# Two-layer transformer trunk with gated convolution, forget-gated attention and cross-attention

A Trainium2 kernel in Tile, and a series of changes to it. Each change is traced through the code, then its result is given.

The residual is held as eight tiles `x[j]` of 128 features by 512 tokens, each token multiplied by a factor that `scale.d` records, while `scale.eps` holds `EPS` times that factor squared. Each of the two layers runs a half-step gated FFN, a mixer of gated convolution and causal attention, cross-attention to a memory, and a second half-step FFN; the last one ends in `leave`, which normalises and stores the output. Matmul operands are split into a high and a low float32r part, and `mm3` accumulates three products per pair in one of eight PSUM tiles. `Weights` loads weight blocks ahead into the `big` pool and splits them into `whi` and `wlo` units, two ahead of use. ScalarE and VectorE do the splits and elementwise work, GpSimd does the `pow` and the softmax scaling, and the dependencies recorded on each tile order the engines.

## The inputs

The reference program's inputs, by name, type and shape:

~~~text
x: float32 [1, 512, 1024]
mem: float32 [1, 256, 1024]
g_ffn1: float32 [2, 1024]
w_ffn1_gu: float32 [2, 1024, 5632]
w_ffn1_down: float32 [2, 2816, 1024]
g_mix: float32 [2, 1024]
w_mix_in: float32 [2, 1024, 3080]
w_conv: float32 [2, 3, 512]
b_f: float32 [2, 8]
g_conv_out: float32 [2, 512]
g_att_out: float32 [2, 512]
w_mix_out: float32 [2, 1024, 1024]
g_xattn: float32 [2, 1024]
g_mem: float32 [2, 1024]
w_xq: float32 [2, 1024, 1024]
w_xkv: float32 [2, 1024, 2048]
w_xo: float32 [2, 1024, 1024]
g_ffn2: float32 [2, 1024]
w_ffn2_gu: float32 [2, 1024, 5632]
w_ffn2_down: float32 [2, 2816, 1024]
g_final: float32 [1024]
~~~

## The kernel

This version passes the check below. Parts that the changes do not touch are left out, as marked.

~~~python
from contextlib import ExitStack
import concourse.bass as bass
import concourse.tile as tile
from concourse import mybir
from concourse._compat import with_exitstack
F32 = mybir.dt.float32
F32R = mybir.dt.float32r
AF = mybir.ActivationFunctionType
ALU = mybir.AluOpType
AX = mybir.AxisListType
PSUM = bass.MemoryType.PSUM
P = 128
D = 1024
S = 512
NM = 256
DEPTH = 2
DFF = 2816
KD = D // P
CW = 512
NT = S // P
NH = 8
NXH = 4
EPS = 1e-6
CHUNKS = (256, 512, 512, 512, 512, 512)
C_ID, C_ONE, C_MASK, C_COEF = 0, 128, 256, 768
N_COEF = 12
N_CONST = C_COEF + N_COEF
BIG_BUFS = 12
UNIT_BUFS = 3
AHEAD = 2
T_BUFS = 56
class Weights:
    def __init__(self, nc, big_pool, unit_pool):
        self.nc, self.big_pool, self.unit_pool = nc, big_pool, unit_pool
        self.raws, self.units, self.limits = [], [], []
        self.loaded = self.freed = self.split = self.taken = 0
        self.tiles, self.ready = {}, {}
        self.limit, self.slow = 0, 0
    def big(self, shape, dt=F32):
        return self.big_pool.tile(
            list(shape), dt, name="big", tag="big", padded_shape=[P, 1024 // shape[2] , shape[2]]
        )
    def raw(self, w, k0, nk, *cols):
        limit = self.limit
        if self.slow:
            self.slow -= 1
            limit = min(limit, self.limits[-1])
        self.limits.append(limit)
        self.raws.append((w, k0, nk, cols))
        return len(self.raws) - 1
    def unit(self, r, pre=None, after=None, keep=False):
        self.units.append((r, pre, after or (lambda: self.free(r)), keep))
    def block(self, w, k0, nk, *cols):
        self.unit(self.raw(w, k0, nk, *cols))
    def quads(self, w, c0, n):
        r, tmp = {}, {}
        def raw(q, h):
            r[q, h] = self.raw(w, 2 * h + (4 if q[0] == "2" else 0), 2, (c0 + (DFF if q[1] == "2" else 0), n))
        def tt(out, a, b, op):
            self.nc.vector.tensor_tensor(out=out, in0=a, in1=b, op=op)
            return out
        def block(q, h):
            return self.tiles[r[q, h]]
        def keep():
            pass
        def t3(h):
            tmp[h] = self.big((P, 2, n))
            return tt(tmp[h], block("22", h), block("12", h), ALU.subtract)
        def t2(h):
            return tt(tmp[h], tmp[h], block("11", h), ALU.add)
        def t1(h):
            return tt(block("11", h), block("12", h), block("11", h), ALU.subtract)
        def t4(h):
            return tt(block("21", h), block("21", h), tmp.pop(h), ALU.subtract)
        def freeing(*qs):
            return lambda: [self.free(r[q]) for q in qs]
# ... lines 77 to 97 left out
    def free(self, r):
        del self.tiles[r]
        self.freed += 1
        self.load()
    def load(self, most=None):
        while self.loaded < len(self.raws) and self.loaded - self.freed < self.limits[self.loaded]:
            if most is not None and self.loaded >= most:
                break
            w, k0, nk, cols = self.raws[self.loaded]
# ... lines 107 to 116 left out
    def prefetch(self, n=AHEAD):
        while self.split < len(self.units) and self.split < self.taken + n:
            r, pre, after, keep = self.units[self.split]
            src = pre() if pre else self.tiles[r]
            if keep:
                hi, lo = (self.big(src.shape, F32R) for _ in range(2))
            else:
                k, m = src.shape[1:]
                hi, lo = (
                    self.unit_pool.tile([P, k, m], F32R, name=e, tag=e, padded_shape=[P, 1024 // m, m])
                    for e in ("whi", "wlo")
                )
            self.nc.scalar.copy(out=hi, in_=src)
            self.nc.vector.tensor_tensor(out=lo, in0=src, in1=hi.bitcast(F32), op=ALU.subtract)
            self.ready[self.split] = (hi, lo)
            self.split += 1
            after()
    def take(self):
        self.prefetch(1)
        u = self.ready.pop(self.taken)
        self.taken += 1
        self.prefetch()
        return u
@with_exitstack
def trunk(ctx, tc, a, consts, out):
    nc = tc.nc
    cpool = ctx.enter_context(tc.tile_pool(name="cpool", bufs=1))
    big_pool = ctx.enter_context(tc.tile_pool(name="big", bufs=BIG_BUFS))
    unit_pool = ctx.enter_context(tc.tile_pool(name="unit", bufs=UNIT_BUFS))
    tpool = ctx.enter_context(tc.tile_pool(name="t", bufs=T_BUFS))
    spool = ctx.enter_context(tc.tile_pool(name="small", bufs=8))
    pspool = ctx.enter_context(tc.tile_pool(name="ps", bufs=8, space=PSUM))
    def T(dt=F32, shape=(P, 512)):
        return tpool.tile(list(shape), dt, name="t", tag="t")
    def SM(n):
        return spool.tile([P, n], F32, name="s", tag="s", padded_shape=[P, 8])
    def PS():
        return pspool.tile([P, 512], F32, name="ps", tag="ps")
    mm = nc.tensor.matmul
    def mm3(ps, lhs, rhs, first, last):
        pairs = ((lhs[0], rhs[0]), (lhs[0], rhs[1]), (lhs[1], rhs[0]))
        for i, (x, y) in enumerate(pairs):
            mm(ps, x, y, start=first and i == 0, stop=last and i == 2)
    def split(src, shape=(P, 512), n=None):
        hi, lo = T(F32R, shape), T(F32R, shape)
        h, l = (hi, lo) if n is None else (hi[:, :n], lo[:, :n])
        nc.scalar.copy(out=h, in_=src)
        nc.vector.tensor_tensor(out=l, in0=src, in1=h.bitcast(F32), op=ALU.subtract)
        return hi, lo
    def split_scaled(src, col, shape=(P, 512), hi=None, lo=None):
        if hi is None:
            hi, lo = T(F32R, shape), T(F32R, shape)
        nc.scalar.activation(out=hi, in_=src, func=AF.Copy, scale=col)
        nc.vector.scalar_tensor_tensor(
            out=lo, in0=src, scalar=col, in1=hi.bitcast(F32), op0=ALU.mult, op1=ALU.subtract
        )
        return hi, lo
    cst = cpool.tile([P, N_CONST], F32, name="cst")
# ... lines 175 to 177 left out
    def coef(i, n=1):
        return cst[:, C_COEF + i : C_COEF + i + n]
    warm = cpool.tile([1, 1], F32, name="warm")
    nc.vector.memset(warm, 0.0)
    nc.scalar.activation(out=warm, in_=warm, func=AF.Silu)
    names = ("g_ffn1", "g_mix", "g_xattn", "g_mem", "g_ffn2")
    grow = cpool.tile([P, P], F32, name="grow")
    nc.vector.memset(grow, 0.0)
    gcol = cpool.tile([P, P], F32, name="gcol")
    grow1 = cpool.tile([16, P], F32, name="grow1")
    nc.scalar.dma_start(out=grow1, in_=a["g_ffn1"].rearrange("l (j p) -> (l j) p", p=P))
    bf_row = cpool.tile([1, DEPTH * NH], F32, name="bf_row")
    def load_small():
# ... lines 191 to 205 left out
        nc.sync.dma_start(out=cst[:, C_MASK:], in_=consts[:, C_MASK:])
    xin = {}
    for t in range(NT):
        xin[t] = big_pool.tile([P, D], F32, name="big", tag="big")
        nc.sync.dma_start(out=xin[t], in_=a["x"][0, t * P : (t + 1) * P, :])
    W = Weights(nc, big_pool, unit_pool)
    for l in range(DEPTH):
        for which in (1, 2):
# ... lines 214 to 235 left out
            for op, c, i in ffn_plan():
# ... lines 237 to 239 left out
                elif op == "product":
                    if c not in product:
                        product[c] = W.quads(gu, c0, CHUNKS[c])
                    product[c](i)
# ... lines 244 to 268 left out
    def gain(n, l, j):
        return gcol[:, 16 * names.index(n) + 8 * l + j :][:, :1]
    def col(i):
        return gcol[:, i : i + 1]
    bf_rep = cpool.tile([1, DEPTH, 8, NH, 2], F32, name="bf_rep")
    bf_v = bf_row.rearrange("o (l h) -> o l h", l=DEPTH)
    bf_col = cpool.tile([P, DEPTH], F32, name="bf_col")
    mhalf = cpool.tile([P, NT], F32, name="mhalf")
    nc.vector.memset(mhalf, -0.5)
    class Scale:
        def __init__(self):
            self.d, self.eps = (cpool.tile([P, NT], F32, name=e) for e in ("d", "eps"))
        def set(self):
            nc.vector.scalar_tensor_tensor(
                out=self.eps, in0=self.d, scalar=EPS, in1=self.d, op0=ALU.mult, op1=ALU.mult
            )
        def change(self, norm):
            for j in range(KD):
                nc.vector.tensor_mul(out=x[j], in0=x[j], in1=norm.rb)
            nc.vector.tensor_mul(out=self.d, in0=self.d, in1=norm.r)
            self.set()
    scale = Scale()
    def rsqrt_mean(out, v, width, eps=None):
        if eps is None:
            nc.vector.tensor_scalar(
                out=v, in0=v, scalar1=1.0 / width, scalar2=EPS, op0=ALU.mult, op1=ALU.add
            )
        else:
            nc.vector.scalar_tensor_tensor(
                out=v, in0=v, scalar=1.0 / width, in1=eps, op0=ALU.mult, op1=ALU.add
            )
        nc.gpsimd.tensor_tensor(out=out, in0=v, in1=mhalf[:, : v.shape[1]], op=ALU.pow)
    class Norm:
        def __init__(self, width):
            self.width, self.acc = width, None
        def add(self, src):
            sq = T()
            nc.scalar.activation(out=sq, in_=src, func=AF.Square)
            if self.acc is None:
                self.acc = sq
            else:
                nc.vector.tensor_add(out=self.acc, in0=self.acc, in1=sq)
        def column(self):
            ps = PS()
            for t in range(NT):
                nc.tensor.transpose(
                    ps[:, t * P : (t + 1) * P], self.acc[:, t * P : (t + 1) * P], ident
                )
            v = SM(NT)
            nc.vector.tensor_reduce(
                out=v, in_=ps.rearrange("p (t f) -> p t f", t=NT), axis=AX.X, op=ALU.add
            )
            self.r = SM(NT)
            rsqrt_mean(self.r, v, self.width, scale.eps if self.width == D else None)
            if self.width != D:
                nc.vector.tensor_mul(out=self.r, in0=self.r, in1=scale.d)
            self.acc = None
        def spread(self):
            ps = PS()
            for t in range(NT):
                nc.tensor.transpose(
                    ps[:, t * P : (t + 1) * P], self.r[:, t : t + 1].broadcast_to([P, P]), ident
                )
            self.rb = T()
            nc.scalar.copy(out=self.rb, in_=ps)
    class Normed:
        def __init__(self, g):
            self.g, self.norm, self.h = g, Norm(D), [None] * KD
        def add(self, j):
            self.h[j] = split_scaled(x[j], self.g(j))
            self.norm.add(x[j])
    def normed(n, l):
        return Normed(lambda j: gain(n, l, j))
    def project(ps, w, h, c0=0, ks=None, nk=KD, first=None, last=None, n=512):
        ks = range(nk) if ks is None else ks
        for k in ks:
            mm3(
                ps[:, :n], [u[:, k, c0 : c0 + P] for u in w], [u[:, :n] for u in h[k]],
                first=(k == 0) if first is None else first and k == ks[0],
                last=(k == nk - 1) if last is None else last and k == ks[-1],
            )
    class FfnNormed:
        def __init__(self, g, normed=False):
            self.g, self.norm, self.r, self.rd = g, None if normed else Norm(D), None, scale.d
            self.f, self.h, self.s, self.made = {}, {}, {}, {}
        def add(self, j):
            f = self.f[j] = T()
            nc.scalar.activation(out=f, in_=x[j], func=AF.Copy, scale=self.g(j))
            self.h[j] = split(f)
            if self.norm:
                self.norm.add(x[j])
        def column(self):
            if self.norm:
                self.norm.column()
                self.r, self.rd = self.norm.r, SM(NT)
                nc.vector.tensor_mul(out=self.rd, in0=self.r, in1=scale.d)
        def silu(self, g, src, t):
            r = self.r[:, t : t + 1] if self.r is not None else 1.0
            nc.scalar.activation(out=g, in_=src, func=AF.Silu, scale=r)
        def times(self, g, src, t):
            nc.vector.scalar_tensor_tensor(
                out=g, in0=src, scalar=self.rd[:, t : t + 1], in1=g, op0=ALU.mult, op1=ALU.mult
            )
        def part(self, i, k):
            if i in (1, 2, 4):
                half = slice(256, 512) if i == 4 else slice(0, 256)
                return [e[:, half] for e in self.h[k if i == 1 else k + 4]]
            return [e[:, k % 2, :] for e in self.made[i, k // 2]]
        def prepare(self, i):
            for k in range(4):
                a, b = self.f[k], self.f.get(k + 4)
                if i == 7:
                    s = self.s[k] = T()
                    o = s[:, :256]
                    nc.vector.tensor_sub(out=o, in0=a[:, :256], in1=a[:, 256:])
                elif i == 6:
                    s = self.s[k]
                    o = s[:, 256:]
                    nc.vector.tensor_add(out=s[:, :256], in0=a[:, 256:], in1=b[:, 256:])
                    nc.vector.tensor_sub(out=o, in0=s[:, :256], in1=a[:, :256])
                elif i == 5:
# ... lines 390 to 399 left out
    def ffn_normed(n, l, normed=False):
        return FfnNormed(lambda j: gain(n, l, j), normed)
    def swiglu_half(n, after=None, early=None):
# ... lines 403 to 442 left out
        def plain(i):
            if not i:
                banks.extend(PS() for _ in range(NT))
            w = W.take()
# ... lines 447 to 464 left out
        def turn(c):
            g = [act.pop((c, t)) for t in range(NT)]
            turned[c] = []
            for f in range(CHUNKS[c] // P):
                ps = PS()
                for t in range(NT):
                    nc.tensor.transpose(ps[:, t * P : (t + 1) * P], g[t][:, f * P : (f + 1) * P], ident)
                turned[c].append(split(ps))
        def down(c, i):
            nk = CHUNKS[c] // P
            w = W.take()
            for e in range(2):
# ... lines 477 to 479 left out
                nc.vector.scalar_tensor_tensor(
                    out=x[j], in0=ps, scalar=0.5, in1=x[j], op0=ALU.mult, op1=ALU.add
                )
                if c == len(CHUNKS) - 1:
                    after.add(j)
            if i == 3:
                del turned[c]
        def leave(c):
            xs, gfin = {}, [T(), T()]
            for h in range(2):
                g = a["g_final"][h * 512 : (h + 1) * 512].rearrange("(o d) -> o d", o=1)
                nc.sync.dma_start(out=gfin[h], in_=g.broadcast_to([P, 512]))
            for h in range(2):
                for t in range(NT):
                    ps = PS()
                    for j in range(4):
                        nc.tensor.transpose(
                            ps[:, j * P : (j + 1) * P], x[4 * h + j][:, t * P : (t + 1) * P], ident
                        )
                    xs[t, h] = T()
                    nc.scalar.copy(out=xs[t, h], in_=ps)
            turn(c)
            w = [W.take() for _ in range(4)]
            for t in range(NT):
                ss, v, r = SM(2), SM(1), SM(1)
                for h in range(2):
                    ps, o = PS(), xs[t, h]
                    for k in range(4):
                        mm3(
                            ps, [e[:, t * P : (t + 1) * P] for e in turned[c][k]],
                            [e[:, k % 2, :] for e in w[2 * h + k // 2]], k == 0, k == 3,
                        )
                    nc.vector.scalar_tensor_tensor(
                        out=o, in0=ps, scalar=0.5, in1=o, op0=ALU.mult, op1=ALU.add
                    )
                    sq = T()
                    nc.scalar.activation(out=sq, in_=o, func=AF.Square, accum_out=ss[:, h : h + 1])
                nc.vector.tensor_add(out=v, in0=ss[:, 0:1], in1=ss[:, 1:2])
                rsqrt_mean(r, v, D, scale.eps[:, t : t + 1])
                for h in range(2):
                    o = xs.pop((t, h))
                    nc.vector.scalar_tensor_tensor(
                        out=o, in0=o, scalar=r, in1=gfin[h],
                        op0=ALU.mult, op1=ALU.mult,
                    )
                    nc.sync.dma_start(
                        out=out[0, t * P : (t + 1) * P, h * 512 : (h + 1) * 512], in_=o
                    )
        for op, c, i in ffn_plan():
            if after is None and c == len(CHUNKS) - 1 and op != "product":
                if op == "turn":
                    leave(c)
                continue
            if op == "plain":
                plain(i)
            elif op == "product":
                product(c, i)
            elif op == "turn":
                turn(c)
                if early and c == 2:
                    small()
            else:
                down(c, i)
        n.h.clear()
        n.made.clear()
    class Conv:
        def __init__(self, l, n):
            self.l, self.n, self.norm, self.y = l, n, Norm(CW), []
            self.rb2 = T()
            nc.scalar.activation(out=self.rb2, in_=n.norm.rb, func=AF.Square)
        def step(self, kind, i):
            ps = PS()
# ... lines 552 to 557 left out
            if kind == "zb":
                nc.vector.tensor_mul(out=t, in0=ps, in1=self.n.norm.rb)
                nc.vector.tensor_mul(out=t, in0=t, in1=self.u)
                self.norm.add(t)
                self.y.append(t)
                return
            nc.vector.tensor_mul(out=t, in0=ps, in1=self.c)
            self.u = o = T()
            tap = [col(104 + 12 * self.l + 4 * k + i) for k in range(3)]
            nc.scalar.activation(out=o, in_=t, func=AF.Copy, scale=tap[2])
            for s, w in ((1, tap[1]), (2, tap[0])):
                nc.vector.scalar_tensor_tensor(
                    out=o[:, s:], in0=t[:, : 512 - s], scalar=w, in1=o[:, s:], op0=ALU.mult, op1=ALU.add
                )
    def scaled(y, norm, base):
        for i, t in enumerate(y):
            nc.vector.scalar_tensor_tensor(
                out=t, in0=t, scalar=col(base + i), in1=norm.rb, op0=ALU.mult, op1=ALU.mult
            )
            yield split(t)
    def forget_bias(l, n, ps, q):
        z, ab = T(), T()
        nc.vector.tensor_mul(out=z, in0=ps, in1=n.norm.rb)
        bf = bf_col[:, l : l + 1]
        nc.vector.tensor_scalar(out=z, in0=z, scalar1=bf, scalar2=None, op0=ALU.add)
        nc.vector.scalar_tensor_tensor(out=ab, in0=z, scalar=-1.0, in1=z, op0=ALU.mult, op1=ALU.min)
        nc.vector.tensor_scalar(out=z, in0=z, scalar1=0.0, scalar2=None, op0=ALU.min)
        nc.scalar.activation(out=ab, in_=ab, func=AF.Exp)
        nc.scalar.activation(out=ab, in_=ab, func=AF.Ln, bias=1.0)
        nc.vector.tensor_sub(out=z, in0=z, in1=ab)
        c = T()
        nc.vector.memset(ab, 1.0)
        nc.vector.tensor_tensor_scan(out=c, data0=ab, data1=z, initial=0.0, op0=ALU.mult, op1=ALU.add)
        hi = T(F32R)
        nc.scalar.copy(out=hi, in_=c)
        nc.vector.tensor_scalar(out=c, in0=c, scalar1=coef(0), scalar2=None, op0=ALU.mult)
        nc.vector.scalar_tensor_tensor(
            out=c, in0=hi.bitcast(F32), scalar=coef(1), in1=c, op0=ALU.mult, op1=ALU.add
        )
        for b in (0, 64):
            r = slice(64 - b, 128 - b)
            nc.vector.tensor_scalar(
                out=q[b][r, 1, :], in0=c[r, :], scalar1=coef(2)[r], scalar2=coef(3)[r],
                op0=ALU.mult, op1=ALU.add,
            )
        nc.vector.tensor_scalar(
            out=c, in0=c, scalar1=coef(4), scalar2=coef(5), op0=ALU.mult, op1=ALU.add
        )
        return c
    def by_size(a, b, c):
        return [a[:, :P], b[:, : 2 * P], a[:, P:], c]
    def pair():
        both = W.big((P, 2, 512), F32R)
        return both[:, 0, :], both[:, 1, :]
    def mixer(l, n, after):
        wf_raw = spool.tile([P, KD, NH], F32, name="wf_raw", tag="wf_raw", bufs=1)
# ... lines 614 to 627 left out
        wf2 = spool.tile([P, KD, NH, 2], F32, name="wf2", tag="wf2", bufs=1)
        nc.vector.tensor_copy(out=wf2, in_=wf_raw.unsqueeze(3).broadcast_to([P, KD, NH, 2]))
        wf = [unit_pool.tile([P, KD, P], F32R, name=f"w{e}", tag=f"w{e}") for e in ("hi", "lo")]
# ... lines 631 to 638 left out
        for t in range(NT):
            both = W.big((P, 8, 128), F32R)
            hi, lo = both[:, :, :64], both[:, :, 64:]
            split_scaled(
                pv[t].rearrange("p (h d) -> p h d", h=NH), n.norm.r[:, t : t + 1], hi=hi, lo=lo
            )
# ... lines 645 to 651 left out
        def head_rows(kind, p):
# ... lines 653 to 655 left out
            nc.vector.scalar_tensor_tensor(
                out=t, in0=ps, scalar=64 ** -0.5 if kind == "q" else 1.0, in1=n.norm.rb,
                op0=ALU.mult, op1=ALU.mult,
            )
            if kind == "k" and p == 0:
                c.append(forget_bias(l, n, pf, q))
            for b in (0, 64):
# ... lines 663 to 670 left out
                else:
# ... lines 672 to 677 left out
                    nc.scalar.activation(
                        out=k[b][o, 1, :], in_=c[0][o, :], func=AF.Copy, scale=coef(6 + p)[o]
                    )
        def scores(h):
            b = 64 * (h % 2)
            den, inv = SM(NT), SM(NT)
            w, pss = by_size(T(), T(), T()), by_size(PS(), PS(), PS())
            for t in range(NT):
                m = (t + 1) * P
                ts_, o, ps = slice(t * P, m), w[t], pss[t]
                for e in range(2):
                    mm(ps, q[b][:, e, ts_], k[b][:, e, :m], start=not e, stop=e == 1)
                neg = SM(1)
                nc.vector.tensor_tensor_reduce(
                    out=o, in0=ps, in1=cst[:, C_MASK + 512 - m : C_MASK + 512],
                    scale=-1.0, scalar=3.0e38, op0=ALU.add, op1=ALU.min, accum_out=neg,
                )
                nc.scalar.activation(
                    out=o, in_=o, func=AF.Exp, bias=neg, scale=-1.0, accum_out=den[:, t : t + 1]
                )
            nc.vector.reciprocal(out=inv, in_=den)
            for t in range(NT):
                nc.gpsimd.tensor_tensor(
                    out=w[t], in0=w[t], in1=inv[:, t : t + 1].broadcast_to([P, (t + 1) * P]), op=ALU.mult
                )
            wsm[h] = w
        def turn(h):
            w = wsm.pop(h)
            his, los, pss = ([f() for _ in range(3)] for f in (lambda: T(F32R), lambda: T(F32R), PS))
            for kt, ps in enumerate(by_size(*pss)[::-1]):
                for t in range(kt, NT):
                    nc.tensor.transpose(
                        ps[:, (t - kt) * P : (t - kt + 1) * P],
                        w[t][:, kt * P : (kt + 1) * P], ident,
                    )
            for i, m in ((2, 512), (1, 256), (0, 512)):
                hi, lo, ps = his[i][:, :m], los[i][:, :m], pss[i][:, :m]
                nc.scalar.copy(out=hi, in_=ps)
                nc.vector.tensor_tensor(out=lo, in0=ps, in1=hi.bitcast(F32), op=ALU.subtract)
            wt[h] = list(zip(by_size(*his)[::-1], by_size(*los)[::-1]))
        def weigh(h):
            p, b = h // 2, 64 * (h % 2)
            w = wt.pop(h)
            ps = PS()
            for kt in range(NT):
                for e in range(2):
                    mm(
                        ps[:, kt * P :], v[kt][:, h, :], w[kt][e],
                        start=kt == e == 0, stop=kt == NT - 1 and e == 1,
                    )
            if not b:
                y[p] = T()
            o = y[p][b : b + 64, :]
            nc.scalar.copy(out=o, in_=ps[64:, :])
            nc.vector.tensor_add(out=o, in0=ps[:64, :], in1=o)
            if b:
                norm.add(y[p])
        jobs = list(MIX)
        def job(n):
            for _ in range(n):
                kind, i = jobs.pop(0)
                (head_rows if kind in "qk" else conv.step)(kind, i)
        job(MIX_FIRST)
        for h in range(NH + 2):
            if h < NH:
                scores(h)
            job(MIX_STEP[h])
            if h >= 2:
                weigh(h - 2)
            if 1 <= h <= NH:
                turn(h - 1)
            if h == 1:
                scale.change(n.norm)
            if h == 4:
                memory_load()
            if h == 6:
                memory_norm()
            if h == 8:
                m = memory(l)
        n.h = None
        conv.norm.column()
        kT = memory_keys(m, 0, 2)
        conv.norm.spread()
        norm.column()
        kT += memory_keys(m, 2, 2)
        norm.spread()
        yc = list(scaled(conv.y, conv.norm, 88 + 4 * l))
        kT += memory_keys(m, 4, 2)
        ya = list(scaled(y, norm, 96 + 4 * l))
        kT += memory_keys(m, 6, 2)
        y = yc + ya
        for j in range(KD):
            ps = PS()
            project(ps, W.take(), y)
            nc.vector.tensor_add(out=x[j], in0=ps, in1=x[j])
            after.add(j)
        return kT, memory_values(m)
    mem_in = {}
    def memory_load():
        for t in range(2):
            for h in range(2):
                mem_in[t, h] = T()
                nc.sync.dma_start(
                    out=mem_in[t, h], in_=a["mem"][0, t * P : (t + 1) * P, h * 512 : (h + 1) * 512]
                )
    def memory_norm():
        for t in range(2):
            ss = SM(2)
            for h in range(2):
                sq = T()
                nc.scalar.activation(
                    out=sq, in_=mem_in[t, h], func=AF.Square, accum_out=ss[:, h : h + 1]
                )
            v, r = SM(1), SM(1)
            nc.vector.tensor_add(out=v, in0=ss[:, 0:1], in1=ss[:, 1:2])
            rsqrt_mean(r, v, D)
            for h in range(2):
                nc.vector.tensor_scalar(
                    out=mem_in[t, h], in0=mem_in[t, h], scalar1=r, scalar2=None, op0=ALU.mult
                )
    def memory(l):
        m = []
        for jj in range(4):
            ps = PS()
            for e in range(2):
                j = 2 * jj + e
                for t in range(2):
                    nc.tensor.transpose(
                        ps[:, (2 * e + t) * P : (2 * e + t + 1) * P],
                        mem_in[t, j // 4][:, (j % 4) * P : (j % 4 + 1) * P], ident,
                    )
            hi, lo = (e.rearrange("p (e m) -> p e m", e=2) for e in pair())
            for e in range(2):
                split_scaled(
                    ps[:, e * NM : (e + 1) * NM], gain("g_mem", l, 2 * jj + e),
                    hi=hi[:, e, :], lo=lo[:, e, :],
                )
                m.append((hi[:, e, :], lo[:, e, :]))
        mem_in.clear()
        return m
    def memory_keys(m, j0, nj):
        kT = []
        for jj in range(j0 // 2, (j0 + nj) // 2):
            hi, lo = T(F32R, (P, 2, NM)), T(F32R, (P, 2, NM))
            for e in range(2):
                ps = PS()
                project(ps, W.take(), m, n=NM)
# ... lines 825 to 830 left out
    def memory_values(m):
        v = [[None, None], [None, None]]
        for c in range(2):
# ... lines 834 to 843 left out
            for t in range(2):
                v[t][c] = split(pv[t])
        return v
    def cross_attention(l, n, kT, v, after):
# ... lines 848 to 850 left out
        def query(j):
# ... lines 852 to 858 left out
            while pq and j >= 1:
                i, ps = pq.pop(0)
                t = T()
                nc.vector.scalar_tensor_tensor(
                    out=t, in0=ps, scalar=256 ** -0.5, in1=n.norm.rb, op0=ALU.mult, op1=ALU.mult
                )
                q[i] = hi, lo = pair()
                nc.scalar.copy(out=hi, in_=t)
                nc.vector.tensor_tensor(out=lo, in0=t, in1=hi.bitcast(F32), op=ALU.subtract)
        def scores(h):
            den, neg = SM(NT), SM(NT)
            out = []
            for tt in range(2):
                ps = PS()
                p3 = ps.rearrange("p (t m) -> p t m", t=2)
                for e in range(2):
                    t = 2 * tt + e
                    for d in range(2):
                        j = 2 * h + d
                        mm3(
                            p3[:, e, :], [z[:, t * P : (t + 1) * P] for z in q[j]], kT[j], d == 0, d == 1
                        )
                nc.vector.tensor_reduce(
                    out=neg[:, 2 * tt : 2 * tt + 2], in_=p3, axis=AX.X, op=ALU.max, negate=True
                )
                w = T(shape=(P, 2, NM))
                for e in range(2):
                    t = 2 * tt + e
                    nc.scalar.activation(
                        out=w[:, e, :], in_=p3[:, e, :], func=AF.Exp, bias=neg[:, t : t + 1],
                        accum_out=den[:, t : t + 1],
                    )
                out.append(w)
            inv = SM(NT)
            nc.vector.reciprocal(out=inv, in_=den)
            nc.vector.tensor_mul(out=inv, in0=inv, in1=scale.d)
            for tt in range(2):
                nc.gpsimd.tensor_tensor(
                    out=out[tt], in0=out[tt],
                    in1=inv[:, 2 * tt : 2 * tt + 2].unsqueeze(2).broadcast_to([P, 2, NM]), op=ALU.mult,
                )
            return out
        def turn(w):
            out = []
            for mt in range(2):
                ps = PS()
                for t in range(NT):
                    nc.tensor.transpose(
                        ps[:, t * P : (t + 1) * P], w[t // 2][:, t % 2, mt * P : (mt + 1) * P], ident
                    )
                out.append(split(ps))
            return out
        def weigh(h, w):
            for d in range(2):
                c0 = (h % 2) * 256 + d * P
                ps = PS()
                for mt in range(2):
                    mm3(ps, [e[:, c0 : c0 + P] for e in v[mt][h // 2]], w[mt], mt == 0, mt == 1)
                o[2 * h + d] = split(ps)
        ws, wt = {}, {}
        for h in range(NXH):
            query(2 * h)
            if h >= 2:
                weigh(h - 2, wt.pop(h - 2))
            if h >= 1:
                ws[h - 1] = scores(h - 1)
            query(2 * h + 1)
            if h >= 1:
                wt[h - 1] = turn(ws.pop(h - 1))
        n.h = None
        ws[3] = scores(3)
        weigh(2, wt.pop(2))
        pss = [PS() for _ in range(2)]
        ww = [W.take() for _ in range(2)]
        project(pss[0], ww[0], o, ks=range(0, 6), first=True, last=False)
        wt[3] = turn(ws.pop(3))
        project(pss[1], ww[1], o, ks=range(0, 6), first=True, last=False)
        weigh(3, wt.pop(3))
        def done(j, ps):
            nc.vector.tensor_add(out=x[j], in0=ps, in1=x[j])
            after.add(j)
        ps2, w2 = PS(), W.take()
        project(ps2, w2, o, ks=range(0, 6), first=True, last=False)
        for i in range(2):
            project(pss[i], ww[i], o, ks=range(6, 8), first=False, last=True)
            done(i, pss[i])
        project(ps2, w2, o, ks=range(6, 8), first=False, last=True)
        done(2, ps2)
        for j in range(3, KD):
            ps = PS()
            project(ps, W.take(), o)
            done(j, ps)
    x = [cpool.tile([P, 512], F32, name=f"x{j}") for j in range(KD)]
    n = ffn_normed("g_ffn1", 0, normed=True)
    for t in range(NT):
        ss, v = SM(2), SM(1)
        sq = T()
        nc.scalar.activation(out=sq, in_=xin[t][:, :512], func=AF.Square, accum_out=ss[:, 0:1])
        sq = T()
        nc.vector.tensor_tensor_reduce(
            out=sq, in0=xin[t][:, 512:], in1=xin[t][:, 512:],
            scale=1.0, scalar=0.0, op0=ALU.mult, op1=ALU.add, accum_out=ss[:, 1:2],
        )
        nc.vector.tensor_add(out=v, in0=ss[:, 0:1], in1=ss[:, 1:2])
        r = scale.d[:, t : t + 1]
        rsqrt_mean(r, v, D)
        nc.scalar.activation(out=xin[t][:, :512], in_=xin[t][:, :512], func=AF.Copy, scale=r)
        nc.vector.tensor_scalar(
            out=xin[t][:, 512:], in0=xin[t][:, 512:], scalar1=r, scalar2=None, op0=ALU.mult
        )
    scale.set()
    def bring(q):
        for j in (2 * q, 2 * q + 1):
            ps = PS()
            for t in range(NT):
                nc.tensor.transpose(
                    ps[:, t * P : (t + 1) * P], xin[t][:, j * P : (j + 1) * P], ident
                )
            nc.vector.tensor_copy(out=x[j], in_=ps)
            n.add(j)
    bring(0)
    W.prefetch()
    early = bring
    for l in range(DEPTH):
        n2 = normed("g_mix", l)
        swiglu_half(n, n2, early)
        early = None
        n3 = normed("g_xattn", l)
        kv = mixer(l, n2, n3)
        n4 = ffn_normed("g_ffn2", l)
        cross_attention(l, n3, *kv, n4)
        if l == DEPTH - 1:
            swiglu_half(n4)
        else:
            n = ffn_normed("g_ffn1", l + 1)
            swiglu_half(n4, n)
MIX_COL = {"q": 1536, "k": 2048, "zc": 512, "zv": 1024, "zb": 0}
_CONV = [(n, i) for i in range(4) for n in ("zc", "zv", "zb")]
_HEADS = [[("q", p), ("k", p)] for p in range(4)]
MIX = (
    _HEADS[0] + _CONV[:4] + _HEADS[1] + _CONV[4:6] + _HEADS[2] + _CONV[6:8] + _HEADS[3] + _CONV[8:]
)
MIX_FIRST = 5
MIX_STEP = [1, 3, 1, 3, 1, 3, 1, 1, 1, 0]
def ffn_plan():
    out, last = [("plain", 0, i) for i in range(4)], len(CHUNKS) - 1
    for c in range(1, len(CHUNKS)):
        d = [("down", c - 1, i) for i in range(4)]
        p = {i: ("product", c, i) for i in range(1, 8)}
        t = ("turn", c - 1, 0)
        out += [p[1], t, p[7], d[0], p[2], d[1], p[6], d[2], p[5], p[4], p[3], d[3]]
    out += [("turn", last, 0)] + [("down", last, i) for i in range(4)]
    return out
_INS = [
# ... lines 1013 to 1034 left out
def kernel(**inputs):
# ... lines 1036 to 1040 left out
    for name in _INS:
        v = np.ascontiguousarray(inputs[name])
        arrays[f"in_{name}"] = v
        aps[name] = nc.dram_tensor(
# ... lines 1045 to 1047 left out
    consts = nc.dram_tensor("in_consts", (P, N_CONST), F32, kind="ExternalInput").ap()
    out = nc.dram_tensor("out_0", (1, S, D), F32, kind="ExternalOutput").ap()
# ... lines 1050 to 1054 left out
~~~

## The check

Each version is built for the chip and then run in the instruction-level simulator with its race detector on. The run must end, and the outputs must be finite and agree with the reference within bounds. A version can fail by a data race (a PSUM bank conflict among them), a semaphore race, a deadlock, NaN or inf, wrong values, a read of memory that it has not written, or a refusal by the build. The simulator fills memory that was never written with NaN and refuses most reads of bytes that still belong to an earlier tile. Tile gives a tile its slot at its first write; tiles of one tag take their slots in the order in which the code first writes them, while other ready work may be reordered; a deadlock over slots is found when the kernel is built.

## Change 1, to the kernel above

~~~diff
--- before.py
+++ after.py
@@ -351,11 +351,14 @@
         def __init__(self, g, normed=False):
             self.g, self.norm, self.r, self.rd = g, None if normed else Norm(D), None, scale.d
             self.f, self.h, self.s, self.made = {}, {}, {}, {}
-        def add(self, j):
+        def add(self, j, first=None):
             f = self.f[j] = T()
+            if first is not None:
+                self.h[j] = split_scaled(first, self.g(j))
+                nc.vector.tensor_copy(out=x[j], in_=first)
             nc.scalar.activation(out=f, in_=x[j], func=AF.Copy, scale=self.g(j))
-            self.h[j] = split(f)
-            if self.norm:
+            if first is None:
+                self.h[j] = split(f)
                 self.norm.add(x[j])
         def column(self):
             if self.norm:
@@ -950,23 +953,26 @@
             done(j, ps)
     x = [cpool.tile([P, 512], F32, name=f"x{j}") for j in range(KD)]
     n = ffn_normed("g_ffn1", 0, normed=True)
+    ss = SM(2 * NT)
     for t in range(NT):
-        ss, v = SM(2), SM(1)
         sq = T()
-        nc.scalar.activation(out=sq, in_=xin[t][:, :512], func=AF.Square, accum_out=ss[:, 0:1])
+        nc.scalar.activation(
+            out=sq, in_=xin[t][:, :512], func=AF.Square, scale=D ** -0.5,
+            accum_out=ss[:, 2 * t : 2 * t + 1],
+        )
         sq = T()
         nc.vector.tensor_tensor_reduce(
-            out=sq, in0=xin[t][:, 512:], in1=xin[t][:, 512:],
-            scale=1.0, scalar=0.0, op0=ALU.mult, op1=ALU.add, accum_out=ss[:, 1:2],
+            out=sq, in0=xin[t][:, 512:], in1=xin[t][:, 512:], scale=1.0 / D, scalar=EPS,
+            op0=ALU.mult, op1=ALU.add, accum_out=ss[:, 2 * t + 1 : 2 * t + 2],
         )
-        nc.vector.tensor_add(out=v, in0=ss[:, 0:1], in1=ss[:, 1:2])
+    for t in range(NT):
         r = scale.d[:, t : t + 1]
-        rsqrt_mean(r, v, D)
+        nc.vector.tensor_add(out=r, in0=ss[:, 2 * t : 2 * t + 1], in1=ss[:, 2 * t + 1 : 2 * t + 2])
+        nc.gpsimd.tensor_tensor(out=r, in0=r, in1=mhalf[:, :1], op=ALU.pow)
         nc.scalar.activation(out=xin[t][:, :512], in_=xin[t][:, :512], func=AF.Copy, scale=r)
         nc.vector.tensor_scalar(
             out=xin[t][:, 512:], in0=xin[t][:, 512:], scalar1=r, scalar2=None, op0=ALU.mult
         )
-    scale.set()
     def bring(q):
         for j in (2 * q, 2 * q + 1):
             ps = PS()
@@ -974,10 +980,10 @@
                 nc.tensor.transpose(
                     ps[:, t * P : (t + 1) * P], xin[t][:, j * P : (j + 1) * P], ident
                 )
-            nc.vector.tensor_copy(out=x[j], in_=ps)
-            n.add(j)
+            n.add(j, ps)
     bring(0)
-    W.prefetch()
+    W.prefetch(1)
+    scale.set()
     early = bring
     for l in range(DEPTH):
         n2 = normed("g_mix", l)
~~~

It rebuilds the prologue so that the mean square is formed in one shared `ss` tile and finished in `scale.d`, has `FfnNormed.add` take the first split straight from `ps`, and moves `scale.set()` after `W.prefetch(1)`. Two things are to be checked: whether each column of `scale.d` receives its mean square with `EPS` counted exactly once, and whether `h[j]`, `f[j]` and `x[j]` describe the same values.

With `D` at 1024, `scale=D ** -0.5` is 1/32 inside the square, so ScalarE sums x²/1024 over the first 512 features into column 2t of `ss`. VectorE scales each product by `1.0 / D` and starts its sum from `scalar=EPS` in column 2t+1, so the seed enters once per row. The eight columns fill `SM(2 * NT)`. `tensor_add` puts mean square plus `EPS` into `scale.d[:, t : t + 1]`, and GpSimd raises that column to -0.5 in place. `bring(0)` and `W.prefetch(1)` do not read `scale.eps`, and `swiglu_half` starts after `scale.set()`. Each column is right, and `scale.eps` is written before it is needed. `take` calls `prefetch` before and after each pop, so the shallower `W.prefetch(1)` drops no split.

`split_scaled(first, self.g(j))` makes `hi` from `ps` times the gain and `lo` as that product minus `hi`. `x[j]` copies `ps`, and `f` is `x[j]` times the same gain, so `hi` and `lo` stand for `f` as the two halves of `split(f)` did. The only object whose `self.norm` is None is filled by `bring`, which always passes `ps`, so `self.norm.add` never meets None. All three describe the same values.

Verdict: it passes the check.

Result: the version passed the check.

## Change 2, to the kernel above

~~~diff
--- before.py
+++ after.py
@@ -515,7 +515,10 @@
                     sq = T()
                     nc.scalar.activation(out=sq, in_=o, func=AF.Square, accum_out=ss[:, h : h + 1])
                 nc.vector.tensor_add(out=v, in0=ss[:, 0:1], in1=ss[:, 1:2])
-                rsqrt_mean(r, v, D, scale.eps[:, t : t + 1])
+                nc.vector.tensor_scalar(
+                    out=v, in0=v, scalar1=1.0 / D, scalar2=EPS, op0=ALU.mult, op1=ALU.add
+                )
+                nc.gpsimd.tensor_tensor(out=r, in0=v, in1=mhalf[:, 0:1], op=ALU.pow)
                 for h in range(2):
                     o = xs.pop((t, h))
                     nc.vector.scalar_tensor_tensor(
@@ -746,8 +749,6 @@
                 weigh(h - 2)
             if 1 <= h <= NH:
                 turn(h - 1)
-            if h == 1:
-                scale.change(n.norm)
             if h == 4:
                 memory_load()
             if h == 6:
~~~

It removes the call `scale.change(n.norm)` from `mixer` and, in `leave`, replaces `rsqrt_mean` with `scale.eps` by an inline computation with the constant `EPS`. Two things are to be checked: whether every term added to `x[j]` carries the same factor `scale.d` as `x[j]` itself, and whether `EPS` in `leave` matches the scale of `xs` closely enough for the bounds.

`scale.change` applied one per-token number twice: it multiplied all eight `x[j]` by `norm.rb` and `self.d` by `norm.r`, which `spread` makes the same number, and then renewed `scale.eps`. Without the call, `x[j]` keeps the factor of the prologue, and so do both tiles. The FFN takes the factor through `self.rd`, `Norm.column` through `in1=scale.d`, and cross-attention through `inv`. The mixer's `n.h` was split from `x[j]` before the head loop, so `n.norm.rb` still fits it. Every added term keeps the factor of `x[j]`.

In `leave`, `xs` carries that factor d, so the exact guard is `EPS` times d². The prologue makes d² equal to 1/(s + `EPS`) for a token of mean square s. The stored token therefore starts at s/(s + `EPS`), just under one, and residual terms are added at that scale. An error of 2e-2 in `r` needs about 4e-2 in `v`, which is 40000 times `EPS`; the dropped guard reaches 4e-2 only where s is about 2.4e-5 or less. Unless the input tokens are that faint or the added terms nearly cancel the residual, both guards vanish beside `v`, and the output stays within bounds.

Verdict: it passes the check.

Result: the version passed the check.

## Change 3, on top of change 1

~~~diff
--- before.py
+++ after.py
@@ -518,7 +518,10 @@
                     sq = T()
                     nc.scalar.activation(out=sq, in_=o, func=AF.Square, accum_out=ss[:, h : h + 1])
                 nc.vector.tensor_add(out=v, in0=ss[:, 0:1], in1=ss[:, 1:2])
-                rsqrt_mean(r, v, D, scale.eps[:, t : t + 1])
+                nc.vector.tensor_scalar(
+                    out=v, in0=v, scalar1=1.0 / D, scalar2=EPS, op0=ALU.mult, op1=ALU.add
+                )
+                nc.gpsimd.tensor_tensor(out=r, in0=v, in1=mhalf[:, 0:1], op=ALU.pow)
                 for h in range(2):
                     o = xs.pop((t, h))
                     nc.vector.scalar_tensor_tensor(
@@ -749,8 +752,6 @@
                 weigh(h - 2)
             if 1 <= h <= NH:
                 turn(h - 1)
-            if h == 1:
-                scale.change(n.norm)
             if h == 4:
                 memory_load()
             if h == 6:
~~~

It drops `scale.change(n.norm)` from the head loop of `mixer` and makes the final normalisation in `leave` add plain `EPS` before the `pow`, in place of `scale.eps`. Two things are to be checked: whether the output stays within bounds when `v` gets `EPS` at the scale that `xs` has, and whether `scale.d` and `scale.eps` describe the stored `x[j]` wherever they are read.

`xs` in `leave` is the transpose of `x[j]`, which holds d·X, and the FFN term added to it carries d through `self.rd`. The exact addend to the mean square is `EPS` times d². In the version it starts from, the prologue makes d the power -0.5 of mean square s plus `EPS`, so a stored token begins at s/(s + `EPS`), just under one, and the residual terms are added in the same units. Replacing `EPS`·d² by 1e-6 moves `v` by their difference. `r` moves by half of the relative change, so 2e-2 needs about 4e-2 of `v`, against an addend of 1e-6. The old addend reaches 4e-2 only where s is about 2.4e-5 or less. Unless the input tokens are that faint or the added terms nearly cancel the residual, the output stays within bounds.

After the prologue's `pow`, the only printed writer of `scale.d` was `change`, which multiplied `x[j]` and `scale.d` by the same per-token number and then called `self.set()`. With its call gone, `x[j]` is never rescaled, `scale.d` keeps the prologue's d, and `scale.eps` keeps the value that `scale.set()` wrote after `W.prefetch(1)`. `Norm.column`, `self.rd` and `inv` all read the factor that `x[j]` still has.

Verdict: it passes the check.

Result: the version passed the check.

## Change 4, on top of change 1

~~~diff
--- before.py
+++ after.py
@@ -793,7 +793,10 @@
                 )
             v, r = SM(1), SM(1)
             nc.vector.tensor_add(out=v, in0=ss[:, 0:1], in1=ss[:, 1:2])
-            rsqrt_mean(r, v, D)
+            nc.vector.tensor_scalar(
+                out=v, in0=v, scalar1=1.0 / D, scalar2=EPS, op0=ALU.mult, op1=ALU.add
+            )
+            nc.gpsimd.tensor_tensor(out=r, in0=v, in1=mhalf[:, 0:1], op=ALU.pow)
             for h in range(2):
                 nc.vector.tensor_scalar(
                     out=mem_in[t, h], in0=mem_in[t, h], scalar1=r, scalar2=None, op0=ALU.mult
@@ -894,7 +897,6 @@
                 out.append(w)
             inv = SM(NT)
             nc.vector.reciprocal(out=inv, in_=den)
-            nc.vector.tensor_mul(out=inv, in0=inv, in1=scale.d)
             for tt in range(2):
                 nc.gpsimd.tensor_tensor(
                     out=out[tt], in0=out[tt],
~~~

It replaces the `rsqrt_mean` call in `memory_norm` by two explicit instructions and deletes the `tensor_mul` that applies `scale.d` to `inv` in `cross_attention`. Two things are to be checked: whether the weights scaled by `inv` give a result in the units of the stored residual `x[j]`, and whether `mhalf[:, 0:1]` and `v` give the `pow` the operands that the memory norm requires.

In the version it starts from, the prologue leaves in `scale.d` the reciprocal RMS of each input token, and `x[j]` holds the residual times it. At `h == 1` of each mixer, `scale.change(n.norm)` multiplies `x[j]` by `norm.rb` and `scale.d` by `norm.r`, so the stored tile stays d·X with d the reciprocal RMS of X at that point. The softmax weights sum to one after `reciprocal`, and the memory values they multiply were normalised without d. The deleted `tensor_mul` was the one step that gave the product the factor d. `done` now computes d·X + A, which stands for X + A/d.

The error is the token's own RMS on the attention term, for 512 tokens, eight `j` and both layers. No line makes that RMS one, and a later norm scales the whole sum, so it cannot restore the ratio. This place fails.

In `memory_norm`, `v` is one column holding the sum of squares; it becomes `v`/1024 plus `EPS`, and `mhalf[:, 0:1]` is -0.5. That is the body of `rsqrt_mean` and holds. The wrong residual reaches `out` through `leave`.

Verdict: it gives wrong values.

Result: the version gave wrong values.

~~~text
output 0 (1, 512, 1024): relative error 5.344e-01 (under 2e-2 is asked for); farthest at (0, 95, 364): 1.413111686706543 for -1.5345959663391113
~~~
